# A change to a kernel

A Trainium2 kernel in raw Bass. Each change is traced through the code before it is run; then its result is given, and at the end why.

## The inputs

From the reference program:

~~~python
D_MODEL = 1024
BATCH = 1
SEQ = 1024
DEPTH = 1
PLE_DIM = 256
GDN_HEADS = 4
GDN_HEAD_DIM = 128
GDN_WIDTH = GDN_HEADS * GDN_HEAD_DIM
GDN_CONV = 4
GDN_CHUNK = 64
SB_HEADS = 8
SB_HEAD_DIM = 64
SB_WIDTH = SB_HEADS * SB_HEAD_DIM
SB_BLOCK = 128
D_MIX = GDN_WIDTH + SB_WIDTH
IN_COLS = 4 * GDN_WIDTH + 2 * GDN_HEADS + 3 * SB_WIDTH
N_GROUPS = 8
EXPERTS_PER_GROUP = 8
N_EXPERTS = N_GROUPS * EXPERTS_PER_GROUP
TOP_K = 2
D_EXPERT = D_MODEL // 4
MOE_BLOCK = 128
EPS = 1e-6
kernel_name = 'hybrid_gdn_stickbreak_hmoe_block'
_drawn_inputs = setup_inputs
def setup_inputs(seed: int = 0) -> dict:
    key = jax.random.key(seed)
    ks = jax.random.split(key, 22)
    f32 = jnp.float32
    def normal(k, shape, scale):
        return jax.random.normal(k, shape, f32) * scale
    def gain(k, shape):
        return 1.0 + 0.02 * jax.random.normal(k, shape, f32)
    return {
        'x': normal(ks[0], (BATCH, SEQ, D_MODEL), 1.0),
        'p': normal(ks[1], (DEPTH, BATCH, SEQ, PLE_DIM), 1.0),
        'ln_mix': gain(ks[2], (DEPTH, D_MODEL)),
        'w_in': normal(ks[3], (DEPTH, D_MODEL, IN_COLS), D_MODEL ** -0.5),
        'conv_w': normal(ks[4], (DEPTH, GDN_CONV, 3 * GDN_WIDTH), GDN_CONV ** -0.5),
        'a_log': jnp.log(jax.random.uniform(ks[5], (DEPTH, GDN_HEADS), f32, 1.0, 16.0)),
        'dt_bias': normal(ks[6], (DEPTH, GDN_HEADS), 0.1),
        'gdn_norm_w': gain(ks[7], (DEPTH, GDN_HEAD_DIM)),
        'sb_norm_w': gain(ks[8], (DEPTH, SB_HEAD_DIM)),
        'w_out': normal(ks[9], (DEPTH, D_MIX, D_MODEL), D_MIX ** -0.5),
        'ln_moe': gain(ks[10], (DEPTH, D_MODEL)),
        'w_router_group': normal(ks[11], (DEPTH, D_MODEL, N_GROUPS), D_MODEL ** -0.5),
        'b_router_group': normal(ks[12], (DEPTH, N_GROUPS), 0.01),
        'w_router_expert': normal(ks[13], (DEPTH, D_MODEL, N_EXPERTS), D_MODEL ** -0.5),
        'b_router_expert': normal(ks[14], (DEPTH, N_EXPERTS), 0.01),
        'w_expert_gate': normal(ks[15], (DEPTH, N_EXPERTS, D_MODEL, D_EXPERT), D_MODEL ** -0.5),
        'w_expert_up': normal(ks[16], (DEPTH, N_EXPERTS, D_MODEL, D_EXPERT), D_MODEL ** -0.5),
        'w_expert_down': normal(ks[17], (DEPTH, N_EXPERTS, D_EXPERT, D_MODEL), D_EXPERT ** -0.5),
        'ln_ple': gain(ks[18], (DEPTH, D_MODEL)),
        'w_ple_gate': normal(ks[19], (DEPTH, D_MODEL, D_MODEL), D_MODEL ** -0.5),
        'w_ple_proj': normal(ks[20], (DEPTH, PLE_DIM, D_MODEL), PLE_DIM ** -0.5),
        'ln_final': gain(ks[21], (D_MODEL,)),
    }
def setup_inputs(seed=0):
    import zlib
    import numpy as np
    out = dict(_drawn_inputs(seed))
    spreads = {}
    factors = {'a_log': 5.089,
     'dt_bias': 8.0,
     'gdn_norm_w': 5.471,
     'sb_norm_w': 3.176,
     'ln_moe': 3.077,
     'b_router_group': 6.598,
     'b_router_expert': 6.183,
     'ln_ple': 8.0,
     'ln_final': 2.748}
    for name, (base, spread) in spreads.items():
        noise = np.random.default_rng([zlib.crc32(name.encode()), seed]).standard_normal(out[name].shape)
        drawn = base * np.exp(spread * noise) if base else spread * noise
        out[name] = jnp.asarray(drawn.astype(out[name].dtype))
    for name, factor in factors.items():
        out[name] = (out[name] * factor).astype(out[name].dtype)
    return out
~~~

## The kernel

This version passes the check below. Parts that the changes do not touch are left out, as marked.

~~~python
import numpy as np
import concourse.bass as bass
from concourse import mybir
from contextlib import ExitStack
F32 = mybir.dt.float32
BF16 = mybir.dt.bfloat16
I32 = mybir.dt.int32
U32 = mybir.dt.uint32
ALU = mybir.AluOpType
ACT = mybir.ActivationFunctionType
AX = mybir.AxisListType
ds = bass.ds
P = 128
SEQ, D = 1024, 1024
NT = SEQ // P
KT = D // P
GH, GD, CONV = 4, 128, 4
GW = GH * GD
SH, SD = 8, 64
# ... lines 20 to 30 left out
EPS = 1e-6
BS = 32
NBLK = P // BS
def shape_constants():
    i = np.arange(P)
    row, col = i[:, None], i[None, :]
# ... lines 37 to 44 left out
def stage_front(nc, A, S):
# ... lines 46 to 52 left out
    ident, v_sb, mx = S["ident"], S["v_sb"], S["mx"]
# ... lines 54 to 59 left out
    with ExitStack() as ctx:
        sb = lambda n, s, d=F32: ctx.enter_context(nc.sbuf_tensor(n, s, d))
        pb = lambda n, s, d=F32: ctx.enter_context(nc.psum_tensor(n, s, d))
        sems = []
        def sem(n):
            sems.append(nc.alloc_semaphore(n))
            return sems[-1]
# ... lines 67 to 112 left out
        const_in, nh_done, ss_done, ms_done, rs_done, xn_done, tr_done, hT_done, taps_tr, taps_ok = (sem(n) for n in (
# ... lines 114 to 129 left out
        with nc.Block() as block:
            @block.sync
            def _(sp):
                def load_w(ct):
                    sp.dma_start(w_ct[:, ct % 2], w_v[:, :, column(ct):column(ct) + P]).then_inc(w_in_sem[ct % 2], 16)
                def load_rows(c):
                    sp.dma_start(row_b[:, c % 2], rows_v[c].unsqueeze(0).to_broadcast([P, 3, GH * P])).then_inc(row_in[c % 2], 16)
# ... lines 137 to 143 left out
                for t in range(NT):
                    sp.dma_start(x_sb[:, t, :], x_tok[:, t, :]).then_inc(x_in[t], 16)
                    if t == 0:
                        sp.dma_start(ident[:], A["c_ident"]).then_inc(const_in, 16)
# ... lines 148 to 153 left out
                sp.dma_start(hp[:, 0, :], A["a_log"][0:1, :].to_broadcast([P, GH])).then_inc(hp_in, 16)
                sp.dma_start(hp[:, 1, :], A["dt_bias"][0:1, :].to_broadcast([P, GH])).then_inc(hp_in, 16)
# ... lines 156 to 212 left out
            def _(pe):
# ... lines 214 to 252 left out
                pe.transpose(ps_taps, taps_in[:], ident[0:CONV * NQKV, 0:CONV * NQKV]).then_inc(taps_tr, 1)
# ... lines 254 to 270 left out
                for ct in range(NQK, NCT):
# ... lines 272 to 278 left out
                    if ct == NQK + 2:
                        pe.wait_ge(v_step, 16)
                        pe.wait_ge(a_step, 7)
                        pe.transpose(p_rows, cols[:].rearrange("p n i -> p (n i)"), ident[:]).then_inc(rows_tr, 1)
# ... lines 283 to 292 left out
            def _(act):
                for t in range(NT):
# ... lines 295 to 297 left out
                    act.activation(sq_sb[:, 0], x_sb[:, t, :], ACT.Square, accum_out=ssx[:, t:t + 1]).then_inc(ss_done, 1)
                act.wait_ge(pad_done, 2)
                act.wait_ge(ss_done, NT)
                def conv_and_silu(ct):
# ... lines 302 to 305 left out
                    act.activation(u_sb[:, s, CONV - 1:], ps[s][:], ACT.Copy).then_inc(ch_copied, 1)
# ... lines 307 to 310 left out
                for ct in range(NQK):
# ... lines 312 to 315 left out
                    act.activation(sq_sb[:, ct % 2], y_sb[:, ct % 2], ACT.Square).then_inc(sqr_done, 1)
                for t in range(NT):
# ... lines 318 to 321 left out
                    act.activation(ba_sb[:, t, :], psk[:, 1, GW - ZH:ZH], ACT.Copy).then_inc(tok_read, 1)
# ... lines 323 to 341 left out
                def copy_channels(ct):
# ... lines 343 to 345 left out
                    act.activation(y_sb[:, s], ps[s][:], ACT.Copy).then_inc(ch_copied, 1)
# ... lines 347 to 353 left out
                for t in range(NT):
                    act.wait_ge(tok_done, 2 * NT + t + 1)
                    act.activation(v_sb[:, t, :], psk[:, t % 2, :], ACT.Copy).then_inc(tok_read, 1)
            @block.vector
            def _(dve):
# ... lines 359 to 364 left out
                for t in range(NT + 1):
                    if t < NT:
                        dve.wait_ge(rs_done, t + 1)
# ... lines 368 to 370 left out
                    if t >= 1:
                        dve.wait_ge(tr_done, t)
                        dve.tensor_tensor(hT[:, :, (t - 1) * P:t * P], pst[(t - 1) % 2],
                                          lnw[:].unsqueeze(2).to_broadcast([P, KT, P]), ALU.mult).then_inc(hT_done, 1)
                def convolve(ct):
# ... lines 376 to 380 left out
                    for i in range(CONV - 1):
                        dve.wait_ge(conv_step, ct * (CONV - 1) + i + 1)
                        dve.scalar_tensor_tensor(cacc, u_sb[:, s, i:i + SEQ], taps[:, i, ct:ct + 1], cacc,
                                                 ALU.mult, ALU.add).then_inc(conv_step if i < CONV - 2 else conv_done, 1)
# ... lines 385 to 435 left out
                for c in range(NT):
                    s = c % 2
                    hs = slice(c * GH, (c + 1) * GH)
                    row = lambda n: row_b[:, s, n, :].rearrange("p (h i) -> p h i", h=GH)
# ... lines 440 to 443 left out
                    dve.tensor_tensor(dec[:, s], row(0), b3(cols[:, 0, :]), ALU.subtract).then_inc(diff_step, 1)
# ... lines 445 to 450 left out
                    dve.tensor_tensor(decay_kk[:, hs], dec[:, s], row(2), ALU.mult).then_inc(mat_done, 1)
# ... lines 452 to 459 left out
                for j in range(BS - 1):
# ... lines 461 to 463 left out
                    dve.tensor_tensor(o, l_blk[:, j, j + 1:].unsqueeze(2).to_broadcast([P, m, n]),
                                      x_blk[:, j, 0:n].unsqueeze(1).to_broadcast([P, m, n]), ALU.mult).then_inc(inv_step, 1)
                    dve.wait_ge(inv_step, 3 + 2 * j)
                    dve.tensor_tensor(x_blk[:, j + 1:, 0:n], x_blk[:, j + 1:, 0:n], o, ALU.add).then_inc(
                        inv_step if j < BS - 2 else inv_done, 1)
            @block.gpsimd
            def _(pool):
                pool.memset(neghalf[:], -0.5).then_inc(nh_done, 1)
                pool.wait_ge(nh_done, 1)
                for t in range(NT):
                    pool.wait_ge(ss_done, t + 1)
                    pool.tensor_scalar(rsx[:, t:t + 1], ssx[:, t:t + 1], 1.0 / D, EPS, ALU.mult, ALU.add).then_inc(ms_done, 1)
                    pool.wait_ge(ms_done, t + 1)
                    pool.tensor_tensor(rsx[:, t:t + 1], rsx[:, t:t + 1], neghalf[:], ALU.pow).then_inc(rs_done, 1)
# ... lines 478 to 490 left out
def stage_mixers(nc, A, S):
    ident, masks, dmask = S["ident"], S["masks"], S["dmask"]
# ... lines 493 to 496 left out
    v_sb, mx, x_diag = S["v_sb"], S["mx"], S["x_diag"]
# ... lines 498 to 505 left out
    with ExitStack() as ctx:
        sb = lambda n, s, d=F32: ctx.enter_context(nc.sbuf_tensor(n, s, d))
        pb = lambda n, s, d=F32: ctx.enter_context(nc.psum_tensor(n, s, d))
        sem = lambda n: ctx.enter_context(nc.semaphore(n))
        X, XT, Y = (sb(n, [P, GH, P]) for n in ("X", "XT", "Y"))
# ... lines 511 to 543 left out
        with nc.Block() as block:
            @block.sync
            def _(sp):
# ... lines 547 to 551 left out
                for r in range(P // SD):
                    sp.dma_start(nw[r * SD:(r + 1) * SD, 1:2], A["sb_norm_w"][0].rearrange("(p a) -> p a", a=1)).then_inc(nw_in, 16)
                sp.dma_start(w_o[:], A["w_out"][0].rearrange("(k p) c -> p k c", p=P)).then_inc(wo_in, 16)
                sp.dma_start(b_r[:, 0:NG], A["b_router_group"][0:1, :].to_broadcast([P, NG])).then_inc(small_in, 16)
                sp.dma_start(b_r[:, NG:NG + NE], A["b_router_expert"][0:1, :].to_broadcast([P, NE])).then_inc(small_in, 16)
# ... lines 557 to 568 left out
                sp.dma_start(ln_row[:], A["ln_moe"][0:1, :].to_broadcast([P, D])).then_inc(small_in, 16)
            @block.tensor
            def _(pe):
# ... lines 572 to 602 left out
                def delta(piece, i):
# ... lines 604 to 622 left out
                    elif piece[0] == "y":
# ... lines 624 to 632 left out
                        if n > 1:
                            pe.wait_ge(vb_ok, i + 1)
                            for h in range(GH):
                                last = pe.transpose(GC[:, h, :], X[:, h, :], ident[:])
# ... lines 637 to 688 left out
            def _(act):
                flat = lambda x: x[:].rearrange("p h n -> p (h n)")
                def breaks(g):
# ... lines 692 to 695 left out
                    act.activation(rem[:, e, 0:m], LB[e][:, 0:m], ACT.Sigmoid, scale=-SD ** -0.5)
                    act.activation(brk[:, e, 0:m], LB[e][:, 0:m], ACT.Sigmoid, scale=SD ** -0.5).then_inc(sig_done, 1)
                def evacuate(g):
# ... lines 699 to 702 left out
                    act.activation(wT[:, g // 2 % 2, e, 0:m], TB[e][:, 0:m], ACT.Copy).then_inc(ev_done, 1)
                def attended(i):
                    ts = ROUNDS[i % 2]
                    c = slice(GW + i // 2 * P, GW + (i // 2 + 1) * P)
                    act.wait_ge(pv_done, (i + 1) * NS // 2)
                    if i % 2 == 0:
                        act.activation(mx[:, 0:3:2, c], OB[:, 0:2], ACT.Copy)
                        act.activation(mx[:, 6:8, c], OB[:, 2:4], ACT.Copy).then_inc(at_done, 1)
                    else:
                        act.activation(mx[:, 1, c], OB[:, 0], ACT.Copy)
                        act.activation(mx[:, 3:6, c], OB[:, 1:4], ACT.Copy).then_inc(at_done, 1)
                def scale_w_o(k):
                    act.wait_ge(wo_in, 16)
                    act.wait_ge(nw_in, 48)
                    last = act.activation(w_o[:, k, :], w_o[:, k, :], ACT.Copy, scale=nw[:, k // GH:k // GH + 1])
                    if k == KT - 1:
                        last.then_inc(wo_ok, 1)
                def delta(piece, i):
                    if piece[0:5] == "scale" and 1 <= i <= KT // 2:
                        scale_w_o(2 * (i - 1) + int(piece[5]))
                    if piece[0] == "y":
                        n = int(piece[1])
                        act.wait_ge(y_done, i * LV + n)
                        act.activation(flat(Y), flat(GA), ACT.Copy).then_inc(Y_ok, 1)
                    if piece in ("xq", "y2"):
                        act.wait_ge(xt_done, i * LV + (1 if piece == "xq" else 2))
                        act.activation(flat(XT), flat(GC), ACT.Copy).then_inc(XT_ok, 1)
                    if piece == "square" and i > 0:
                        act.wait_ge(O_ok, i)
                        reach(act, nss_ok, i - 1)
                        act.activation(nsq, mx[:, i - 1, 0:GW], ACT.Square).then_inc(nsq_ok, 1)
                    elif piece == "vn":
                        act.wait_ge(vn_done, i + 1)
                        act.activation(flat(VN), flat(GC), ACT.Copy).then_inc(VN_ok, 1)
# ... lines 737 to 750 left out
            def _(dve):
# ... lines 752 to 757 left out
                def scan(g):
# ... lines 759 to 761 left out
                    first = c1 == (t + 1) * P
                    dve.wait_ge(sig_done, g + 1)
                    if first:
# ... lines 765 to 767 left out
                    place = own[:, 512 - m:] if first else rem[:, e, 0:m]
                    dve.tensor_tensor_scan(Pm[:, e, o + c0:o + c1][:, ::-1], rem[:, e, 0:m][:, ::-1], place[:, ::-1],
                                           Pm[:, e, o + c1:o + c1 + 1], ALU.mult, ALU.add if first else ALU.bypass).then_inc(scan_done, 1)
                def delta(piece, i):
                    s = i % 2
                    hs = slice(i * GH, (i + 1) * GH)
                    b3 = lambda x: x.unsqueeze(2).to_broadcast([P, GH, P])
# ... lines 775 to 780 left out
                    elif piece in ("x", "xT"):
# ... lines 782 to 784 left out
                        to, of = (X, GB) if n == 1 else (XT, GC)
                        dve.copy_predicated(to[:], masks[:, n - 1, :].unsqueeze(1).to_broadcast([P, GH, P]), of[:]).then_inc(X_ok, 1)
# ... lines 787 to 792 left out
                    elif piece == "r":
                        dve.wait_ge(ks_done, i + 1)
                        for h in range(GH):
                            last = dve.scalar_tensor_tensor(R[:, h, :], GA[:, h, :], coef[:, i * GH + h:i * GH + h + 1], vb[:, h, :], ALU.mult, ALU.add)
                        last.then_inc(R_ok, 1)
                        dve.wait_ge(qs_done, i + 1)
                        dve.tensor_tensor(mx[:, i, 0:GW].rearrange("p (h n) -> p h n", h=GH), GB[:], b3(col_q[:, hs]), ALU.mult).then_inc(o_step, 1)
                    elif piece == "s":
                        dve.wait_ge(ds_done, i + 1)
                        dve.wait_ge(Sg_ok, i + 1)
                        dve.tensor_tensor(St[:], Sg[:], GA[:], ALU.add).then_inc(S_ok, 1)
                    elif piece == "o":
                        dve.wait_ge(o_done, i + 1)
                        dve.wait_ge(o_step, i + 1)
                        dve.tensor_tensor(mx[:, i, 0:GW], mx[:, i, 0:GW], GC[:].rearrange("p h n -> p (h n)"), ALU.add).then_inc(O_ok, 1)
                    elif piece == "sum" and i > 0:
                        dve.wait_ge(nsq_ok, i)
                        dve.tensor_reduce(nss[:], nsq.rearrange("p (h n) -> p h n", h=GH), AX.X, ALU.add).then_inc(nss_ok, 1)
                    elif piece == "norm" and i > 0:
                        o = mx[:, i - 1, 0:GW]
                        dve.wait_ge(nrs_ok, i)
                        dve.wait_ge(z_in[1 - s], 16 * ((i - 1) // 2 + 1))
                        for h in range(GH):
                            c = slice(h * GD, (h + 1) * GD)
# ... lines 817 to 823 left out
            def _(pool):
# ... lines 825 to 831 left out
                def begin(i):
# ... lines 833 to 835 left out
                    pool.tensor_tensor(blk(X[:]), x_diag[:, i * GH:(i + 1) * GH, :].unsqueeze(2).to_broadcast([P, GH, NBLK, BS]),
                                       blk(dmask[:].unsqueeze(1).to_broadcast([P, GH, P])), ALU.mult).then_inc(init_ok, 1)
# ... lines 838 to 840 left out
                pool.tensor_copy(own[:, 512 - P:], ident[:]).then_inc(own_ok, 1)
                pool.memset(nhalf[:], -0.5)
                for g in range(G):
# ... lines 844 to 846 left out
                    if k == 5 and i > 0:
                        pool.wait_ge(nss_ok, i)
                        pool.tensor_scalar(nss[:], nss[:], 1.0 / GD, EPS, ALU.mult, ALU.add).then_inc(nms_ok, 1)
# ... lines 850 to 853 left out
FAR = float(1 << 20)
# ... lines 855 to 867 left out
def stage_output_projection(nc, A, S):
    ident, mx, lg_sb = (S[n] for n in ("ident", "mx", "lg_sb"))
# ... lines 870 to 872 left out
    HK = KT // 2
    x_v = A["x"][0].rearrange("(t p) d -> p t d", p=P)
    h_v = S["h_d"].rearrange("(t p) d -> p t d", p=P)
    with ExitStack() as ctx:
        sb = lambda n, s, d=F32: ctx.enter_context(nc.sbuf_tensor(n, s, d))
        pb = lambda n, s, d=F32: ctx.enter_context(nc.psum_tensor(n, s, d))
        sem = lambda n: ctx.enter_context(nc.semaphore(n))
        onehot, rank, npass, tab = S["onehot"], S["rank"], S["npass"], S["tab"]
        val, at_slot, slot_id, choice = S["val"], S["at_slot"], S["slot_id"], S["choice"]
        h_sb, x_sb = S["xg"], S["p_all"].rearrange("p t c -> p (t c)").rearrange("p (s d) -> p s d", s=2)
# ... lines 883 to 889 stand in the diff
        hT = sb("hT4", [P, KT, P])
        p_m = pb("p_m", [P, KT, P])
        p_h = pb("p_h", [P, KT, P])
        p_x = pb("p_x", [P, 2, 512])
        p_r = pb("p_r", [P, NR])
        ps_rank = pb("ps_rank", [P, NT, NE])
        ps_cnt, p_tab = p_h[:, 0, 0:NE], p_m[:, HK, :]
        ps_of = lambda t: ps_rank[:, t, :] if t < NT - 1 else p_h[:, HK, 0:NE]
        i8, i64, steps = sb("i8", [P, NG]), sb("i64", [P, NE]), sb("r_steps", [P, SEQ // CAP])
        before, ones = sb("before", [P, P], BF16), sb("r_ones", [P, P], BF16)
# ... lines 900 to 907 left out
        ep_done, epT_ok, ee_done, ee_ok, pf_in, wp_in = (sem(n) for n in ("ep_done", "epT_ok", "ee_done", "ee_ok", "pf_in", "wp_in"))
        PT = PLE // P
        p_all, w_p, e_first = S["p_all"], S["w_p"], S["e_first"]
        pT = z_sb[:, 0].rearrange("p (t k n) -> p t k n", t=EARLY, k=PT)
# ... lines 912 to 927 stand in the diff
                def load_rows(t, s):
                    sp.dma_start(x_sb[:, s], x_v[:, t, :]).then_inc(x_in[s], 16)
                load_rows(0, 0)
# ... lines 931 to 935 left out
                def store_h(t, s):
                    sp.wait_ge(h_ok, t + 1)
                    sp.dma_start(h_v[:, t, :], h_sb[:, s]).then_inc(h_out[s], 16)
                for t in range(NT):
                    if t + 2 < NT:
                        sp.wait_ge(x_ok, t + 1)
# ... lines 942 to 945 left out
                    if t == NT - 1:
                        for k in range(PT):
                            sp.wait_ge(mm_done, NT - 1 + k)
                            sp.dma_start(w_p[:, k, :], A["w_ple_proj"][0].rearrange("(p k) c -> p k c", k=PT)[:, k, :]).then_inc(wp_in, 16)
                        sp.wait_ge(x_ok, NT)
# ... lines 951 to 957 left out
                    sp.wait_ge(h_out[s], 16 * (NT // 2 + 1))
            @block.gpsimd
            def _(pool):
# ... lines 961 to 966 stand in the diff
                    pool.wait_ge(hs_ok, t + 1)
                    pool.tensor_scalar(hss[:, s:s + 1], hss[:, s:s + 1], 1.0 / D, EPS, ALU.mult, ALU.add).then_inc(hp_step, 1)
                    pool.wait_ge(hp_step, t + 1)
                    pool.tensor_tensor(hss[:, s:s + 1], hss[:, s:s + 1], nh[:, 0:1], ALU.pow).then_inc(hr_ok, 1)
                def constants():
# ... lines 972 to 985 left out
                    pool.wait_ge(far_ok, 1)
                    for s in range(2):
                        pool.indirect_dma_start(out=S["y_d"], out_offset=bass.IndirectOffsetOnAxis(ap=S["row_at"][:, s:s + 1].bitcast(U32), axis=0),
                                                in_=w_o[:, s, :], in_offset=None,
                                                bounds_check=2 * SEQ - 1, oob_is_err=False).then_inc(S["y_out"][s], 16)
                def step(t, s, half_t, first, last):
                    if not last:
                        heads_rms(t + 1, 1 - s)
                    if first:
                        pool.wait_ge(gs_sum, 1)
                        pool.tensor_scalar(gss[:], gss[:], 1.0 / GD, EPS, ALU.mult, ALU.add).then_inc(gs_step, 1)
                        pool.wait_ge(gs_step, 1)
                        pool.tensor_tensor(gss[:], gss[:], nh[:, 0:GH], ALU.pow).then_inc(gs_ok, 1)
                        constants()
                    row_rms(t, s)
                heads_rms(0, 0)
                for t in range(NT):
                    step(t, t % 2, t // 2, t == 0, t == NT - 1)
                for s in range(2):
# ... lines 1005 to 1010 left out
                                        bounds_check=SEQ - 1, oob_is_err=False).then_inc(S["xg_in"][0], 16)
            @block.scalar
            def _(act):
# ... lines 1014 to 1023 stand in the diff
                        act.wait_ge(hs_ok, t)
                    act.activation(hsq, row(t), ACT.Square, accum_out=hss[:, s:s + 1]).then_inc(hs_ok, 1)
                def h_copy(t):
                    act.wait_ge(htr_done, t + 1)
                    act.activation(hT[:].rearrange("p k n -> p (k n)"), p_h[:].rearrange("p k n -> p (k n)"), ACT.Copy).then_inc(hT_ok, 1)
                def step(t, s, half_t, first, last):
                    if not first:
                        if not last:
                            head_squares(t + 1, 1 - s, t)
# ... lines 1033 to 1043 stand in the diff
                def copy_e(t, h):
                    act.wait_ge(ee_done, 2 * t + h + 1)
                    act.activation(half(e_first[:, t], h), p_x[:, h, :], ACT.Copy).then_inc(ee_ok, 1)
                act.wait_ge(ep_done, 1)
                act.activation(pT.rearrange("p t k n -> p (t k n)"), p_m[:, 0:EARLY * PT, :].rearrange("p k n -> p (k n)"), ACT.Copy).then_inc(epT_ok, 1)
                copy_e(0, 0)
                h_copy(NT - 1)
                copy_e(0, 1)
                copy_e(1, 0)
# ... lines 1053 to 1064 stand in the diff
                    dve.tensor_tensor(row(t), x_sb[:, s], p_x[:].rearrange("p a n -> p (a n)"), ALU.add).then_inc(x_ok, 1)
                def norm_h(t, s, nth):
                    dve.wait_ge(hr_ok, t + 1)
                    dve.wait_ge(h_out[s], 16 * nth + 16)
                    if t >= 2:
                        dve.wait_ge(htr_done, t - 1)
                    dve.scalar_tensor_tensor(h_sb[:, s], row(t), hss[:, s:s + 1], ln_row[:], ALU.mult, ALU.mult).then_inc(h_ok, 1)
                def biases(t):
                    dve.wait_ge(r_done, t + 1)
                    dve.tensor_tensor(lg_sb[:, t, :], p_r[:], b_r[:], ALU.add).then_inc(lg_ok, 1)
                def gated_last():
                    g = row(NT - 1, slice(0, GW))
                    dve.wait_ge(gsq_ok, 1)
                    dve.tensor_reduce(gss[:], hsq[:, 0:GW].rearrange("p (h n) -> p h n", h=GH), AX.X, ALU.add).then_inc(gs_sum, 1)
                    dve.wait_ge(gs_ok, 1)
                    dve.tensor_tensor(g.rearrange("p (h n) -> p h n", h=GH), g.rearrange("p (h n) -> p h n", h=GH),
                                      gss[:].unsqueeze(2).to_broadcast([P, GH, GD]), ALU.mult).then_inc(gz_step, 1)
# ... lines 1082 to 1095 stand in the diff
                    op.then_inc(v, 1)
                    links[0] += 1
                    dve.wait_ge(v, links[0])
                def first_of_max(x, m, out):
                    link(dve.tensor_reduce(m, x, AX.X, ALU.max))
                    link(dve.scalar_tensor_tensor(cand[:], x, m, i8[:], ALU.is_ge, ALU.mult))
                    link(dve.tensor_reduce(out, cand[:], AX.X, ALU.min))
                def choose_group(t):
                    at = slice(t, t + 1)
                    dve.wait_ge(lg_ok, t + 1)
                    first_of_max(lg_sb[:, t, 0:NG], m_g[:, at], gi[:])
                    link(dve.scalar_tensor_tensor(big[:], i8[:].unsqueeze(1).to_broadcast([P, EPG, NG]), gi[:],
                                                  lg_sb[:, t, NG:].rearrange("p (g e) -> p e g", g=NG), ALU.is_equal, ALU.mult))
                    link(dve.tensor_reduce(ing[:], big[:], AX.X, ALU.add))
                def choose(t):
                    at = slice(t, t + 1)
                    first_of_max(ing[:], m_1[:, at], idx[:, 0:1])
                    link(dve.tensor_scalar(tmp8[:], i8[:], idx[:, 0:1], -3e38, ALU.is_equal, ALU.mult))
                    link(dve.tensor_tensor(tmp8[:], tmp8[:], ing[:], ALU.add))
                    first_of_max(tmp8[:], m_2[:, at], idx[:, 1:2])
                    for k in range(2):
                        link(dve.scalar_tensor_tensor(eid[:, k:k + 1], gi[:], float(EPG), idx[:, k:k + 1], ALU.mult, ALU.add))
                    link(dve.tensor_scalar(onehot[:, 0, t, :], i64[:], eid[:, 0:1], None, ALU.is_equal))
                    dve.scalar_tensor_tensor(hot[:, t, :], i64[:], eid[:, 1:2], onehot[:, 0, t, :], ALU.is_equal, ALU.add).then_inc(hot_ok, 1)
                    link(dve.tensor_scalar(onehot[:, 1, t, :], i64[:], eid[:, 1:2], None, ALU.is_equal))
                    dve.tensor_tensor(val[:, :, :, t, :], onehot[:, :, t, :].unsqueeze(2).to_broadcast([P, 2, 2, NE]),
                                      choice[:, :, t, :].rearrange("p a k -> p k a").unsqueeze(3).to_broadcast([P, 2, 2, NE]), ALU.mult)
                def place(t):
                    dve.wait_ge(rank_done, t + 1)
                    dve.tensor_tensor(prod[:], onehot[:, :, t, :], ps_of(t).unsqueeze(1).to_broadcast([P, 2, NE]), ALU.mult).then_inc(rank_ok, 1)
                    dve.wait_ge(rank_ok, t + 1)
                    link(dve.tensor_reduce(rank[:, :, t], prod[:], AX.X, ALU.add))
                    dve.tensor_tensor(at_slot[:, :, t, :], slot_id[:].unsqueeze(1).to_broadcast([P, 2, P]),
                                      rank[:, :, t].unsqueeze(2).to_broadcast([P, 2, P]), ALU.is_equal).then_inc(slot_ok, 1)
                def passes_needed():
                    dve.wait_ge(cnt_done, 1)
                    link(dve.tensor_reduce(cmax[:], ps_cnt, AX.X, ALU.max))
                    link(dve.tensor_scalar(below[:], steps[:], cmax[:], None, ALU.is_lt))
                    link(dve.tensor_reduce(cmax[:], below[:], AX.X, ALU.add))
                    link(dve.tensor_copy(npass[:], cmax[:]))
                def first_table():
                    dve.wait_ge(tab_done, 1)
                    link(dve.tensor_scalar(empty[:], p_tab, 0.0, FAR, ALU.is_equal, ALU.mult))
                    link(dve.scalar_tensor_tensor(tabf[:].rearrange("p a e -> p (a e)"), p_tab, -1.0, empty[:], ALU.add, ALU.add))
                    for e in range(2):
                        last = dve.tensor_copy(tab[e * CAP:(e + 1) * CAP, :, 0:NPAIR], tabf[e * CAP:(e + 1) * CAP, :, e::2])
                    last.then_inc(S["tab_ok"], 1)
                add_to_x(0, 0, 0)
# ... lines 1144 to 1156 stand in the diff
                place(NT - 4)
                choose_group(NT - 3)
                choose(NT - 3)
                place(NT - 3)
# ... lines 1161 to 1173 left out
            def _(pe):
                def turn_g(t, first):
                    if not first:
                        pe.wait_ge(gT_ok, t)
# ... lines 1178 to 1196 stand in the diff
                                         start=k == 0, stop=k == KT - 1)
                    if k0 and h:
                        last.then_inc(mm_done, 1)
                def h_transposes(t, s):
                    pe.wait_ge(h_ok, t + 1)
                    for k in range(KT):
                        last = pe.transpose(p_h[:, k, :], h_sb[:, s, k::KT], ident[:])
# ... lines 1204 to 1222 left out
                        last = pe.matmul(p_tab, at_slot[:, k, t, :], val[:, k, :, t, :], start=t + k == 0, stop=t + k == NT)
                    if t == NT - 1:
                        last.then_inc(tab_done, 1)
                def step(t, s, half_t, first, last):
# ... lines 1227 to 1247 stand in the diff
                        within(t - 2)
                    project(s, HK, 1)
                    if not first:
                        route(t - 1)
                    if t >= 2 and not last:
                        if t == 2:
                            pe.wait_ge(rc_ok, 11)
                        earlier(t - 2)
# ... lines 1256 to 1264 stand in the diff
                    for t in range(EARLY):
                        for k in range(PT):
                            last = pe.transpose(p_m[:, PT * t + k, :], p_first[:, t, k::PT], ident[:])
                    last.then_inc(ep_done, 1)
                def embed(t, h):
                    pe.wait_ge(epT_ok, 1)
                    if t == 0:
                        pe.wait_ge(x_ok, NT)
# ... lines 1273 to 1298 left out
def stage_experts_and_embedding(nc, A, S):
    onehot, rank, npass, ident = S["onehot"], S["rank"], S["npass"], S["ident"]
# ... lines 1301 to 1303 left out
    with ExitStack() as ctx:
        sb = lambda n, s, d=F32: ctx.enter_context(nc.sbuf_tensor(n, s, d))
        pb = lambda n, s, d=F32: ctx.enter_context(nc.psum_tensor(n, s, d))
        sem = lambda n: ctx.enter_context(nc.semaphore(n))
# ... lines 1308 to 1337 left out
        gates, x_sb = S["gates"], S["mx"]
# ... lines 1339 to 1353 left out
        xt_done, xT_ok, gu_done, sg_ok, hs_ok, ht_done, hT_ok, y_done, ys_ok = (sem(n) for n in (
            "xt_done", "xT_ok", "gu_done", "sg_ok", "ehs_ok", "ht_done", "hTe_ok", "y_done", "ys_ok"))
        def pairs(e, first, body, last):
            first()
# ... lines 1358 to 1366 left out
        with nc.Block() as block:
            @block.sync
            def _(sp):
# ... lines 1370 to 1389 left out
                sp.dma_start(lnf, A["ln_final"].unsqueeze(0).to_broadcast([P, D])).then_inc(lnf_in, 16)
# ... lines 1391 to 1405 left out
            def _(pool):
# ... lines 1407 to 1447 left out
                def rms(t, n, summed, mid, done):
                    c = ss[:, t % 2, n:n + 1]
                    pool.wait_ge(summed, t + 1)
                    pool.tensor_scalar(c, c, 1.0 / D, EPS, ALU.mult, ALU.add).then_inc(mid, 1)
# ... lines 1452 to 1459 left out
            def _(pe):
                def tokens(s, n, nth):
# ... lines 1462 to 1464 left out
                    for k in range(KT):
                        last = pe.transpose(p_x[:, k, :], xg[:, s, k::KT], ident[:])
                    last.then_inc(xt_done, 1)
                def gate_up(s, n, loads):
# ... lines 1469 to 1471 left out
                    pe.wait_ge(hs_ok, n + 1)
# ... lines 1473 to 1477 left out
                def hidden(n):
                    pe.wait_ge(hs_ok, n + 2)
                    pe.wait_ge(hT_ok, n + 1)
                    for c in range(2):
                        last = pe.transpose(p_h[:, c, :], hs[:, c::2], ident[:])
# ... lines 1483 to 1493 left out
                def one_pass(b):
                    n0 = b * NP
                    tokens(0, n0, b * NPS)
                    def first():
# ... lines 1498 to 1571 left out
            def _(act):
                def one_pass(b):
                    with act.Fori(0, NPS) as j:
                        for r in range(2):
                            n = b * NP + j * 2 + r
                            act.wait_ge(gu_done, n + 2)
                            act.wait_ge(hs_ok, n + 1)
# ... lines 1579 to 1581 left out
                            act.activation(hT[:], p_h, ACT.Copy).then_inc(hT_ok, 1)
# ... lines 1583 to 1589 left out
                def copy_p(t):
# ... lines 1591 to 1593 left out
                    act.activation(flat(pT[:, t % 2]), flat(p_t[t % 2]), ACT.Copy).then_inc(pT_ok, 1)
                def squares(t, n, summed):
                    act.activation(sq, x_sb[:, t, :], ACT.Square, accum_out=ss[:, t % 2, n:n + 1]).then_inc(summed, 1)
                def copy_x(t):
                    act.wait_ge(ft_done, t + 1)
                    act.activation(flat(fT[:, t % 2]), flat(p_x[:]), ACT.Copy).then_inc(fT_ok, 1)
# ... lines 1600 to 1615 left out
                for k in range(KT):
                    act.activation(w_g[:, k, :], w_g[:, k, :], ACT.Copy, scale=lnp[:, k:k + 1]).then_inc(wg_ok, 1)
# ... lines 1618 to 1635 left out
            def _(dve):
                dve.sem_inc(xT_ok, 1)
                dve.sem_inc(hs_ok, 1)
                dve.sem_inc(ys_ok, 1)
                dve.tensor_tensor(ge[:], S["lg_sb"][:, :, 0:NG], S["m_g"][:].unsqueeze(2).to_broadcast([P, NT, NG]), ALU.subtract).then_inc(gate_v, 1)
                dve.tensor_tensor(e2[:], S["m_2"][:], S["m_1"][:], ALU.subtract).then_inc(gate_v, 1)
                dve.wait_ge(exp_ok, 2)
                dve.tensor_reduce(gs[:], ge[:], AX.X, ALU.add).then_inc(gate_v, 1)
                dve.tensor_scalar(den[:], e2[:], 1.0, None, ALU.add).then_inc(gate_v, 1)
# ... lines 1645 to 1654 left out
                def combine(n):
                    dve.wait_ge(sg_ok, n + 1)
                    dve.wait_ge(ht_done, n + 1)
                    dve.tensor_tensor(hs[:], sg[:], p_gu[:, DE:], ALU.mult).then_inc(hs_ok, 1)
# ... lines 1659 to 1662 left out
                def next_slots(b):
                    dve.tensor_scalar(rank[:], rank[:], -float(CAP), None, ALU.add).then_inc(tab_step, 1)
# ... lines 1665 to 1669 left out
                def next_table(b):
# ... lines 1671 to 1673 left out
                    dve.scalar_tensor_tensor(tabf[:], p_tab[:], -1.0, empty[:], ALU.add, ALU.add).then_inc(tab_step, 1)
# ... lines 1675 to 1680 left out
                def one_pass(b):
                    n0 = b * NP
                    take(0, n0)
                    def first():
# ... lines 1685 to 1703 left out
                def mix(t):
                    dve.wait_ge(y_in[t % 2], 16 * (t // 2 + 1))
                    dve.scalar_tensor_tensor(x_sb[:, t, :], y_sb[:, t % 2, 0], gates[:, 0, t:t + 1], x_sb[:, t, :], ALU.mult, ALU.add).then_inc(x2_step, 1)
                    dve.wait_ge(x2_step, t + 1)
                    dve.scalar_tensor_tensor(x_sb[:, t, :], y_sb[:, t % 2, 1], gates[:, 1, t:t + 1], x_sb[:, t, :], ALU.mult, ALU.add).then_inc(x2_ok, 1)
# ... lines 1709 to 1715 left out
                def add_e(t):
                    for h in range(2):
# ... lines 1718 to 1723 left out
                        dve.tensor_tensor(half(x_sb[:, t, :], h), half(x_sb[:, t, :], h), half(gt, h), ALU.add).then_inc(x3_ok, 1)
# ... lines 1725 to 1828 left out
~~~

## The check

Each version is built for the chip and then run in the instruction-level simulator with its race detector on. The run must end, and the outputs must be finite and agree with the reference within bounds. A version can fail by a data race, a semaphore race, a deadlock, NaN or inf, wrong values, a read of memory that it has not written, or a refusal by the build. The simulator fills memory that was never written with NaN and refuses most reads of bytes that still belong to an earlier tile.

## Change 1, to the kernel above

~~~diff
--- before.py
+++ after.py
@@ -883,7 +883,6 @@
         mT = S["w_p"].rearrange("p k n -> p (k n)").rearrange("p (s k n) -> p s k n", s=2, k=KT)
         nh = sb("o_nh", [P, SH])
         msq, hsq = S["e_first"][:, 0].rearrange("p (s n) -> p s n", s=2), S["e_first"][:, 1]
-        of_head = sb("of_head", [P, 2])
         mss = sb("mss", [P, 2, SH])
         gss = sb("gss", [P, GH])
         hss = sb("hss", [P, 2])
@@ -912,16 +911,16 @@
         p_first = z_sb[:, 1].rearrange("p (t c) -> p t c", t=EARLY)
         half = lambda x, h: x[:, h * 512:(h + 1) * 512]
         far_ok = sem("far_ok")
-        const_ok, head_ok = sem("o_const"), sem("head_ok")
+        const_ok = sem("o_const")
         msq_ok, ms_sum, ms_step, ms_ok, m_ok = (sem(n) for n in ("msq_ok", "ms_sum", "ms_step", "ms_ok", "m_ok"))
         gsq_ok, gs_sum, gs_step, gs_ok, gz_step, g_ok = (sem(n) for n in ("gsq_ok", "gs_sum", "gs_step", "gs_ok", "gz_step", "g_ok"))
-        gtr_done, rs_done, gT_ok, mm_done, x_ok, hs_ok, hp_step, hr_ok, h_ok = (sem(n) for n in (
-            "gtr_done", "hf_done", "gT_ok", "mm_done", "x1_ok", "hs_ok", "hp_step", "hr_ok", "h_ok"))
+        gtr_done, str_done, back_done, gT_ok, sT_ok, mm_done, x_ok, hs_ok, hp_step, hr_ok, h_ok = (sem(n) for n in (
+            "gtr_done", "str_done", "back_done", "gT_ok", "sT_ok", "mm_done", "x1_ok", "hs_ok", "hp_step", "hr_ok", "h_ok"))
         htr_done, hT_ok, r_done, lg_ok = (sem(n) for n in ("htr_done", "hT4_ok", "r_done", "lg_ok"))
         x_in = [sem("o_x_in0"), sem("o_x_in1")]
         h_out = [sem("h_out0"), sem("h_out1")]
         row = lambda t, c=slice(None): mx[:, t, c]
-        p_ss, p_rs = p_m[:, HK, 0:SH], p_m[:, HK:, :]
+        heads = lambda t: mx[:, t, GW:].rearrange("p (h n) -> p h n", h=SH)
         with nc.Block() as block:
             @block.sync
             def _(sp):
@@ -961,6 +960,8 @@
                 pool.memset(nh[:], -0.5).then_inc(const_ok, 1)
                 pool.wait_ge(const_ok, 1)
                 def heads_rms(t, s):
+                    pool.wait_ge(ms_sum, t + 1)
+                    pool.tensor_scalar(mss[:, s], mss[:, s], 1.0 / SD, EPS, ALU.mult, ALU.add).then_inc(ms_step, 1)
                     pool.wait_ge(ms_step, t + 1)
                     pool.tensor_tensor(mss[:, s], mss[:, s], nh[:], ALU.pow).then_inc(ms_ok, 1)
                 def row_rms(t, s):
@@ -1014,10 +1015,14 @@
                 def head_squares(t, s, nth):
                     if nth is not None:
                         act.wait_ge(ms_sum, nth)
-                    act.activation(msq[:, s], row(t, slice(GW, None)), ACT.Square).then_inc(msq_ok, 1)
+                    act.wait_ge(back_done, t + 1)
+                    act.activation(msq[:, s], p_m[:, HK:].rearrange("p k n -> p (k n)"), ACT.Square).then_inc(msq_ok, 1)
                 def copy_g(t, s):
                     act.wait_ge(gtr_done, t + 1)
                     act.activation(mT[:, s, 0:HK].rearrange("p k n -> p (k n)"), p_m[:, 0:HK].rearrange("p k n -> p (k n)"), ACT.Copy).then_inc(gT_ok, 1)
+                def copy_s(t, s):
+                    act.wait_ge(str_done, t + 1)
+                    act.activation(mT[:, s, HK:].rearrange("p k n -> p (k n)"), p_m[:, HK:].rearrange("p k n -> p (k n)"), ACT.Copy).then_inc(sT_ok, 1)
                 def h_squares(t, s):
                     act.wait_ge(x_ok, t + 1)
                     if t:
@@ -1033,11 +1038,13 @@
                         h_copy(t - 1)
                     if not last:
                         copy_g(t + 1, 1 - s)
+                        copy_s(t + 1, 1 - s)
                     h_squares(t, s)
                 head_squares(0, 0, None)
                 copy_g(0, 0)
+                act.activation(hsq[:, 0:GW], row(NT - 1, slice(0, GW)), ACT.Square).then_inc(gsq_ok, 1)
+                copy_s(0, 0)
                 head_squares(1, 1, None)
-                act.activation(hsq[:, 0:GW], row(NT - 1, slice(0, GW)), ACT.Square).then_inc(gsq_ok, 1)
                 act.wait_ge(gs_sum, 1)
                 for t in range(NT):
                     step(t, t % 2, t // 2, t == 0, t == NT - 1)
@@ -1053,12 +1060,13 @@
                 copy_e(1, 1)
             @block.vector
             def _(dve):
-                def mean_squares(t, s):
-                    dve.wait_ge(ms_sum, t + 1)
-                    dve.tensor_scalar(mss[:, s], p_ss, 1.0 / SD, EPS, ALU.mult, ALU.add).then_inc(ms_step, 1)
+                def sum_heads(t, s):
+                    dve.wait_ge(msq_ok, t + 1)
+                    dve.tensor_reduce(mss[:, s], msq[:, s].rearrange("p (h n) -> p h n", h=SH), AX.X, ALU.add).then_inc(ms_sum, 1)
                 def norm_heads(t, s):
-                    dve.wait_ge(rs_done, t + 1)
-                    dve.tensor_tensor(mT[:, s, HK:], row(t, slice(GW, None)).rearrange("p (k n) -> p k n", k=HK), p_rs, ALU.mult).then_inc(m_ok, 1)
+                    dve.wait_ge(ms_ok, t + 1)
+                    dve.wait_ge(back_done, t + 1)
+                    dve.tensor_tensor(heads(t), p_m[:, HK:].rearrange("p k (h n) -> p (k h) n", h=2), mss[:, s].unsqueeze(2).to_broadcast([P, SH, SD]), ALU.mult).then_inc(m_ok, 1)
                 def add_to_x(t, s, n):
                     dve.wait_ge(mm_done, t + 1)
                     dve.wait_ge(x_in[s], n * 16 + 16)
@@ -1082,14 +1090,11 @@
                     dve.wait_ge(gz_step, 1)
                     dve.wait_ge(z_in[1], 16 * (NT // 2))
                     dve.tensor_tensor(g, g, z_sb[:, 1], ALU.mult).then_inc(g_ok, 1)
-                for e in range(2):
-                    for h in range(2):
-                        dve.memset(of_head[h * SD:(h + 1) * SD, e:e + 1], float(e == h)).then_inc(head_ok, 1)
                 dve.wait_ge(small_in, 80)
-                mean_squares(0, 0)
+                sum_heads(0, 0)
                 norm_heads(0, 0)
-                mean_squares(1, 1)
                 gated_last()
+                sum_heads(1, 1)
                 norm_heads(1, 1)
                 links = [0]
                 def link(op):
@@ -1144,13 +1149,13 @@
                 norm_h(0, 0, 0)
                 dve.wait_ge(rc_ok, 11)
                 for t in range(1, NT - 1):
-                    mean_squares(t + 1, 1 - t % 2)
+                    sum_heads(t + 1, 1 - t % 2)
                     if t >= 3:
                         place(t - 3)
+                    norm_heads(t + 1, 1 - t % 2)
                     if t >= 2:
                         choose_group(t - 2)
                         choose(t - 2)
-                    norm_heads(t + 1, 1 - t % 2)
                     add_to_x(t, t % 2, t // 2)
                     norm_h(t, t % 2, t // 2)
                     biases(t - 1)
@@ -1178,19 +1183,17 @@
                     for k in range(HK):
                         last = pe.transpose(p_m[:, k, :], row(t, slice(k * P, k * P + P)), ident[:])
                     last.then_inc(gtr_done, 1)
-                def head_sums(t):
-                    pe.wait_ge(msq_ok, t + 1)
+                def turn_back(t):
                     if t:
-                        pe.wait_ge(m_ok, t)
-                    for k in range(HK):
-                        last = pe.matmul(p_ss[:, 2 * k:2 * k + 2], msq[:, t % 2, k * P:k * P + P], of_head[:], start=True, stop=True)
-                    last.then_inc(ms_sum, 1)
-                def head_factors(t):
-                    pe.wait_ge(ms_ok, t + 1)
-                    for h in range(SH):
-                        last = pe.matmul(p_rs[h % 2 * SD:(h % 2 + 1) * SD, h // 2, :], mss[:, t % 2, h:h + 1].to_broadcast([P, SD]), ident[:],
-                                         start=True, stop=True)
-                    last.then_inc(rs_done, 1)
+                        pe.wait_ge(sT_ok, t)
+                    for k in range(HK, KT):
+                        last = pe.transpose(p_m[:, k, :], row(t, slice(k * P, k * P + P)), ident[:])
+                    last.then_inc(back_done, 1)
+                def turn_s(t):
+                    pe.wait_ge(m_ok, t + 1)
+                    for k in range(HK, KT):
+                        last = pe.transpose(p_m[:, k, :], row(t, slice(k * P, k * P + P)), ident[:])
+                    last.then_inc(str_done, 1)
                 def project(s, k0, h):
                     for k in range(k0, k0 + HK):
                         last = pe.matmul(p_x[:, h, :], mT[:, s, k, :], w_o[:, k, h * 512:h * 512 + 512],
@@ -1227,21 +1230,21 @@
                     pe.wait_ge(gT_ok, t + 1)
                     if not first:
                         pe.wait_ge(x_ok, t)
-                    if not first and not last:
-                        head_sums(t + 1)
+                        if not last:
+                            turn_back(t + 1)
                     project(s, 0, 0)
                     project(s, 0, 1)
                     if first:
-                        head_factors(0)
-                        head_sums(1)
+                        turn_s(0)
+                        turn_back(1)
                     else:
                         h_transposes(t - 1, 1 - s)
                     if not last:
                         if t == NT - 2:
                             pe.wait_ge(g_ok, 1)
                         turn_g(t + 1, False)
-                        head_factors(t + 1)
-                    pe.wait_ge(m_ok, t + 1)
+                        turn_s(t + 1)
+                    pe.wait_ge(sT_ok, t + 1)
                     project(s, HK, 0)
                     if last:
                         earlier(t - 2)
@@ -1256,9 +1259,8 @@
                         within(t - 2)
                 pe.wait_ge(wo_ok, 1)
                 pe.wait_ge(small_in, 80)
+                turn_back(0)
                 turn_g(0, True)
-                pe.wait_ge(head_ok, 4)
-                head_sums(0)
                 for t in range(NT):
                     step(t, t % 2, t // 2, t == 0, t == NT - 1)
                 def turn_p():
~~~

### Trace

1. The hunks, in order.
- Hunk 1 drops `of_head` (SBUF [P, 2]).
- Hunk 2 drops `head_ok` and `rs_done`, adds `str_done`, `back_done` and `sT_ok`, replaces `p_ss`/`p_rs` (views of `p_m[:, HK:]`) and adds `heads(t)`, a view of `mx[:, t, GW:]`.
- Hunk 3: Pool `heads_rms` now waits on `ms_sum` and does the mean plus EPS on `mss[:, s]`, incrementing `ms_step`.
- Hunk 4: ACT `head_squares` reads `p_m[:, HK:]` after `back_done`; `copy_s` is new and writes `mT[:, s, HK:]`.
- Hunk 5: ACT order becomes squares(0), `copy_g(0, 0)`, the `hsq` square, `copy_s(0, 0)`, squares(1); `copy_s(t + 1)` is added to step.
- Hunk 6: DVE `sum_heads` reduces `msq` into `mss`; `norm_heads` writes `heads(t)` from `p_m[:, HK:]`.
- Hunk 7: the DVE prologue becomes sum_heads(0), norm_heads(0), gated_last, sum_heads(1), norm_heads(1).
- Hunk 8: in the DVE loop `norm_heads(t + 1)` moves before the choosing.
- Hunks 9 to 11: PE gets `turn_back` and `turn_s` in place of `head_sums` and `head_factors`; `project(s, HK, 0)` now follows `sT_ok`.

2. Layout and values. The old code had channels on partitions in `mx[:, t, GW:]`: `attended` copies OB there, and the old `p_ss` matmul contracted partitions into two heads per 128 block. `turn_back` transposes k = 4..7, columns 512..1023, into `p_m[:, 4:8, :]`, tokens on partitions. The DVE view `"p k (h n) -> p (k h) n"` is [128, 8, 64], matching `heads(t)` and `mss[:, s]` broadcast to [P, 8, 64]. `turn_s` transposes back and `copy_s` fills `mT[:, s, 4:8]` with channels on partitions. The mean uses 1/SD over 64 values, and the factor is mean^-0.5. The arithmetic agrees with the old one.

3. PSUM banks. `p_m` is 8 × 128 × 4 = 4096 bytes, so k 0..3 is one bank and k 4..7 the next. Could ACT and DVE meet in the upper bank? head_squares(t) reads it after `back_done` t+1; norm_heads(t) reads it after `ms_ok` t+1, which follows `ms_step`, `ms_sum` and `msq_ok` of the same t. So the ACT read is complete. turn_s(t) waits `m_ok` t+1, after both reads. turn_back(t) waits `sT_ok` t, after copy_s(t-1). The upper bank is ordered in every pair.

4. Does norm_heads(t) overwrite `mx` while PE still reads it? It waits `back_done` t+1, attached to the last transpose; the Trainium skill's "TensorE: Matmul & The Clock Gate" states that matmuls complete in program order. turn_s(t) then waits `m_ok` t+1. Closed.

5. SBUF reuse. `msq[:, s]` at t is rewritten after `ms_sum` ≥ t-1 or more (step passes nth = t for t+1), covering sum_heads(t-2). `mss[:, s]` is rewritten by sum_heads(t) after `msq_ok` t+1, which follows `back_done`, hence `sT_ok` t, hence norm_heads(t-1) and the earlier one. Pool's in-place pow follows `ms_step`. Both uninitialised-read questions also close: DVE writes all 8 columns of `mss` before Pool reads, and `turn_back` writes the upper bank before ACT does.

6. Operand legality. ACT and DVE may read PSUM; Pool touches only `mss`, `gss`, `hss` and `nh` in the changed part, all SBUF. No instruction has two PSUM tensor inputs. Removing `of_head` leaves no printed use.

7. The prologue is run by hand with semaphore values, all zero at first.
- PE: turn_back(0) gives `back_done` = 1; turn_g(0, True) gives `gtr_done` = 1.
- ACT: squares(0) gives `msq_ok` = 1; copy_g(0, 0); the `hsq` square gives `gsq_ok` = 1.
- DVE: sum_heads(0) gives `ms_sum` = 1.
- Pool: heads_rms(0, 0) waits `ms_sum` ≥ 1, giving `ms_step` = 1 and `ms_ok` = 1.
- DVE: norm_heads(0, 0) gives `m_ok` = 1.
- PE: in step(0), turn_s(0) gives `str_done` = 1; ACT copy_s gives `sT_ok` = 1; turn_back(1) gives `back_done` = 2; ACT squares(1) gives `msq_ok` = 2. ACT then sits at `act.wait_ge(gs_sum, 1)`.

8. DVE enters `gated_last()`. `dve.wait_ge(gsq_ok, 1)` is met, and the reduce gives `gs_sum` = 1. Next comes `dve.wait_ge(gs_ok, 1)`. Who increments `gs_ok`? Only Pool's `pool.tensor_tensor(gss[:], gss[:], nh[:, 0:GH], ALU.pow).then_inc(gs_ok, 1)`, inside step under `if first:`.

9. Where is Pool? After heads_rms(0, 0) it runs step(0, 0, 0, True, False). Its first lines are `if not last:` and `heads_rms(t + 1, 1 - s)`, so heads_rms(1, 1), which now begins with `pool.wait_ge(ms_sum, t + 1)`, a wait for 2. The `gs_sum` branch comes after that call in the same stream.

10. Who raises `ms_sum` to 2? The sole increment is in `sum_heads`, and sum_heads(1, 1) stands after `gated_last()` on DVE. DVE waits for `gs_ok` from Pool; Pool waits for `ms_sum` = 2 from DVE. Each needed instruction sits behind the other's wait in an in-order stream. In the old order mean_squares(1, 1) came before `gated_last()`, giving `ms_step` = 2 without `gs_ok`, so Pool could go on. The move closes the cycle.

11. Could anything release it? PE reaches turn_s(1), which needs `m_ok` = 2 from norm_heads(1, 1), also behind DVE's wait. ACT has `gs_sum` = 1 and proceeds into step(0), then waits for later PE results. Neither increments `gs_ok` or `ms_sum`. The left-out Pool lines 972 to 985 start inside `constants()`, which is called after the `gs_ok` increment, so they cannot help.

12. Weighing: the cycle uses only fixed waits in printed lines and holds on every schedule. The bank, layout and reuse questions closed, and none of them produces an earlier fault. The expected result is a stop in the output projection, DVE on `gs_ok` and Pool on `ms_sum`.

Verdict before the run: it deadlocks (chance of passing: 2 in 100).

### Result

The version deadlocked.

~~~text
DeadlockException: Deadlock detected!
simulate(): machine quiescent with 56 timeline(s) still parked — deadlock:
  core 0 I-5124: parked on SemWait { wait: SyncWait { sync_type: semaphore, id: 195, ant_name: Some("x1_ok"), wait_mode: sem_ge_imm, wait_value: Some(1), wait_reg: None }, receive_overhead_ns: 0 }
  core 0 I-5176: parked on SemWait { wait: SyncWait { sync_type: semaphore, id: 179, ant_name: Some("ms_sum"), wait_mode: sem_ge_imm, wait_value: Some(2), wait_reg: None }, receive_overhead_ns: 35 }
  core 0 I-5282: parked on SemWait { wait: SyncWait { sync_type: semaphore, id: 190, ant_name: Some("str_done"), wait_mode: sem_ge_imm, wait_value: Some(2), wait_reg: None }, receive_overhead_ns: 8 }
[cut]
~~~

## Trying a fix

Step 10 found it: the parked `ms_sum` wait for 2 is Pool's in `heads_rms(1, 1)`, and `str_done` 2 and `x1_ok` 1 lie downstream. The list is cut before `gs_ok`. A repair must put `sum_heads(1, 1)` back before `gated_last()`; `norm_heads(1, 1)` may stay after it.

~~~diff
--- before.py
+++ after.py
@@ -1094,6 +1094,6 @@
                 sum_heads(0, 0)
                 norm_heads(0, 0)
+                sum_heads(1, 1)
                 gated_last()
-                sum_heads(1, 1)
                 norm_heads(1, 1)
                 links = [0]
~~~

`sum_heads(1, 1)` needs `msq_ok` 2, which follows `back_done` 2, `sT_ok` 1 and `m_ok` 1, none of them behind `gated_last()`. Pool then passes `ms_sum` 2 and can raise `gs_ok`. In the loop, `norm_heads(t + 1)` needs only the early `turn_back(t + 1)` and Pool's `heads_rms`, so no second cycle shows. The remaining risk is a race or a left-out wait on the new producers, which the early stop would have hidden. Chance of passing: 88 in 100.

The patched version passed the check.

The run confirms that the new order on DVE removes the cycle and that no second fault stood behind it in the simulator; the patched version was not run on a chip. The patch cures the fault. It gives up the change's early `gated_last()`, which now waits behind `sum_heads(1, 1)`. "A repair must put `sum_heads(1, 1)` back" is too strong: calling `heads_rms(t + 1, 1 - s)` after the `gs_ok` increment on Pool would also break the cycle.

## Why change 1 failed

The rule comes from the code: each engine's stream is in order, so two increments that each stand behind the wait for the other can never be reached. Before the change Pool's order was the same, but `mean_squares(1, 1)` preceded `gated_last()` on DVE, so Pool could go on. A chip would hang too: the Trainium skill's "Debugging Trainium Hangs" names unsatisfiable semaphore waits as a cause.

The trace in hindsight. The forecast before the first run was right, and steps 8 to 10 decided it.

Step 11 places ACT in step(0), waiting for later PE results, and its wait in `copy_s(1, 1)` fits the message. The same step's claim about the left-out Pool lines is partly a guess, but the deadlock bears it out.

The patched version's pass bears out the bank, layout and reuse answers of steps 2 to 5 in the simulator; it does not settle them on a chip.

To carry over. When a change moves an increment behind a wait in one engine's stream, or adds a wait in front of an increment, follow both engines' streams by hand to see whether each increment stands behind the wait for the other. Here the reordering on DVE was enough: Pool's `heads_rms(1, 1)` already waited on DVE before the change, through `ms_step`.
